# A change to a kernel

A Trainium2 kernel in Tile. Each change is traced through the code before it is run; then its result is given, and at the end why.

## The inputs

From the reference program:

~~~python
D_MODEL = 1024
BATCH = 1
SEQ = 256
DEPTH = 2
GDN_HEADS = D_MODEL // 256
GDN_DK = 128
GDN_DV = 128
GDN_CONV = 4
GDN_CHUNK = 64
MOBA_HEADS = D_MODEL // 128
MOBA_DH = 64
MOBA_BLOCK = 256
MOBA_TOPK = 3
MOBA_QCHUNK = 32
ROPE_DIMS = MOBA_DH // 4
ROPE_THETA = 500000.0
GDN_QK_W = GDN_HEADS * GDN_DK
GDN_V_W = GDN_HEADS * GDN_DV
MOBA_W = MOBA_HEADS * MOBA_DH
D_MIX = GDN_V_W + MOBA_W
IN_SPLITS = (GDN_QK_W, GDN_QK_W, GDN_V_W, GDN_HEADS, GDN_HEADS, GDN_V_W, MOBA_W, MOBA_W, MOBA_W)
N_IN = sum(IN_SPLITS)
D_FF = 256 * ((8 * D_MODEL // 3 + 255) // 256)
FFN_CONV = 3
DEEPNORM_ALPHA = (2 * DEPTH) ** 0.25
DEEPNORM_BETA = (8 * DEPTH) ** -0.25
LN_EPS = 1e-5
NORM_EPS = 1e-6
GRID_W = 64
CTX_LEN = 256
N_MIXERS = 2
RET_HEADS = 4
RET_QK_DIM = D_MODEL // RET_HEADS
RET_V_DIM = 2 * D_MODEL // RET_HEADS
RET_CHUNK = 128
NAT_HEAD_DIM = 32
NAT_HEADS = D_MODEL // NAT_HEAD_DIM
NAT_WIN_ROWS = 8
NAT_WIN_COLS = 16
MLP_HIDDEN = 4 * D_MODEL
ROPE_BASE = 10000.0
def setup_inputs(seed=0):
    out = dict(first_inputs(seed))
    for name, value in second_inputs(seed + 1).items():
        if name != "x":
            out[name + "_2"] = value
    return out
def setup_inputs(seed=0):
    import zlib
    import numpy as np
    out = dict(_drawn_inputs(seed))
    spreads = {}
    factors = {'gdn_norm_g': 8.0, 'ffn_conv_b': 8.0, 'ada_b_2': 3.209, 'nat_rpb_2': 64.0}
    for name, (base, spread) in spreads.items():
        noise = np.random.default_rng([zlib.crc32(name.encode()), seed]).standard_normal(out[name].shape)
        drawn = base * np.exp(spread * noise) if base else spread * noise
        out[name] = jnp.asarray(drawn.astype(out[name].dtype))
    for name, factor in factors.items():
        out[name] = (out[name] * factor).astype(out[name].dtype)
    return out
~~~

## The kernel

This version passes the check below. Parts that the changes do not touch are left out, as marked.

~~~python
from contextlib import ExitStack
import numpy as np
import concourse.bass as bass
import concourse.tile as tile
from concourse import mybir
F32 = mybir.dt.float32
F32R = mybir.dt.float32r
AF = mybir.ActivationFunctionType
ALU = mybir.AluOpType
PSUM = bass.MemoryType.PSUM
P = 128
T = 256
D = 1024
KT = 8
FF = 2816
ALPHA = 4.0 ** 0.25
NEG = -1.0e30
def f32(t):
    return t.bitcast(F32)
class K:
    def __init__(self, ctx, tc, a):
        self.ctx, self.tc, self.nc, self.a = ctx, tc, tc.nc, a
        self.uid = 0
        self.cp = ctx.enter_context(tc.tile_pool(name="cp", bufs=1))
        self.wbufs = 5
        self.wp = ctx.enter_context(tc.tile_pool(name="wp", bufs=self.wbufs))
        self.xp = ctx.enter_context(tc.tile_pool(name="xp", bufs=1))
        self.lp = ctx.enter_context(tc.tile_pool(name="lp", bufs=1))
        self.pa = ctx.enter_context(tc.tile_pool(name="pa", bufs=3, space=PSUM))
        self.pb = ctx.enter_context(tc.tile_pool(name="pb", bufs=4, space=PSUM))
        self.pc = ctx.enter_context(tc.tile_pool(name="pc", bufs=1, space=PSUM))
        self.todo, self.units, self.every = [], 0, 4
        self.act_set, self.act_load, self.act_group = None, None, []
    def act(self, out, src, func, **kw):
        tc = self.tc
        name = "silu_and_others" if func == AF.Silu else "natural_log_exp_and_others"
        order = mybir.DependencyInfo(mybir.DependencyClass.NoSync, mybir.DependencyReason.DATA)
        if name != self.act_set:
            load = self.nc.scalar.preload_act_table_set(name).ins
            for i in self.act_group:
                tc.add_manual_dep(load, i.name, order, reason="table")
            self.act_set, self.act_load, self.act_group = name, load, []
        i = self.nc.scalar.activation(out, src, func, **kw).ins
        tc.add_manual_dep(i, self.act_load.name, order, reason="table")
        self.act_group.append(i)
    def pace(self):
        self.units += 1
        if self.todo and self.units % self.every == 0:
            self.todo.pop(0)()
    def nm(self, s):
        self.uid += 1
        return f"{s}_{self.uid}"
    def const(self, name, shape):
        t = self.cp.tile(list(shape), F32, name=self.nm(name), tag=name)
        self.nc.gpsimd.dma_start(t, self.a[name])
        return t
    def psa(self):
        return self.pa.tile([P, 512], F32, name=self.nm("psa"), tag="psa")
    def psb(self):
        return self.pb.tile([P, 512], F32, name=self.nm("psb"), tag="psb")
    def wunit(self, src, k, c):
        nc, wp = self.nc, self.wp
        n = k * c
        self.pace()
        raw = wp.tile([P, 1024], F32, name=self.nm("wr"), tag="wr", bufs=4)
        v = lambda t: t[:, :n].rearrange("p (k c) -> p k c", k=k)
        nc.sync.dma_start(v(raw), src)
        h = wp.tile([P, 1024], F32R, name=self.nm("wh"), tag="wh", bufs=self.wbufs)
        l = wp.tile([P, 1024], F32R, name=self.nm("wl"), tag="wl", bufs=self.wbufs)
        nc.scalar.activation(h[:, :n], raw[:, :n], AF.Copy)
        nc.vector.tensor_tensor(l[:, :n], raw[:, :n], f32(h[:, :n]), op=ALU.subtract)
        return v(h), v(l)
    def split(self, h, l, src):
        self.nc.scalar.activation(h, src, AF.Copy)
        self.nc.vector.tensor_tensor(l, src, f32(h), op=ALU.subtract)
    def mm_cm(self, tiles, xh, xl, ks, first=True, last=True):
        mm = self.nc.tensor.matmul
        nk = len(ks)
        for i in range(nk + 1):
            if i < nk:
                for wh, wl, ps, s, e in tiles:
                    mm(ps, wh(ks[i][0]), xh(ks[i][1]), start=first and s and i == 0, stop=False)
                    mm(ps, wl(ks[i][0]), xh(ks[i][1]), start=False, stop=False)
            if i > 0:
                for wh, wl, ps, s, e in tiles:
                    mm(ps, wh(ks[i - 1][0]), xl(ks[i - 1][1]), start=False, stop=last and e and i == nk)
    def gemm(self, groups, nk, xh, xl, w0=0, apart=False):
        for k0 in range(0, nk, 4):
            kk = min(4, nk - k0)
# ... lines 90 to 104 left out
    def banks(self, m, ntok):
        outs = []
        per = 512 // ntok
        for i in range(m):
            if i % per == 0:
                b = self.psa()
            outs.append((b[:, (i % per) * ntok:(i % per + 1) * ntok], i % per == 0, i % per == per - 1 or i == m - 1))
        return outs
    def proj_cm(self, w, col0, ntiles, xh, xl, consume, ntok=T, nk=KT, w0=0):
        for j in range(0, ntiles, 2):
            outs = self.banks(2, ntok)
            self.gemm([(w, col0 + j * P, outs)], nk, xh, xl, w0=w0, apart=j + 2 == ntiles)
            for i in range(2):
                consume(j + i, outs[i][0])
    def proj_tm(self, w, col0, xh, xl, consume, tts):
        mm = self.nc.tensor.matmul
        ps = [self.psa() if i < 2 else self.psb() for i in range(len(tts))]
        for u in range(4):
            src = w[2 * u * P:(2 * u + 2) * P, col0:col0 + 512].rearrange("(k p) c -> p k c", p=P)
            h, l = self.wunit(src, 2, 512)
            for i, t in enumerate(tts):
                ts = slice(t * P, (t + 1) * P)
                for k in range(2):
                    kk = 2 * u + k
                    mm(ps[i], xh[:, kk, ts], h[:, k], start=kk == 0, stop=False)
                    mm(ps[i], xh[:, kk, ts], l[:, k], start=False, stop=False)
                    mm(ps[i], xl[:, kk, ts], h[:, k], start=False, stop=kk == KT - 1)
        for i, t in enumerate(tts):
            consume(t, ps[i])
    def ln_begin(self, s):
        r1 = self.lp.tile([P, T], F32, name=self.nm("r1"), tag="r1" + s)
        r2 = self.lp.tile([P, T], F32, name=self.nm("r2"), tag="r2" + s)
        return r1, r2
    def ln_add(self, st, r, n):
        nc = self.nc
        r1, r2 = st
        if n == 0:
            nc.scalar.activation(r2, r, AF.Square)
            nc.gpsimd.tensor_scalar(r1, r, 1.0, None, op0=ALU.mult)
        else:
            sq = self.lp.tile([P, T], F32, name=self.nm("sq"), tag="sq", bufs=2)
            nc.scalar.activation(sq, r, AF.Square)
            nc.vector.tensor_tensor(r1, r1, r, op=ALU.add)
            nc.vector.tensor_tensor(r2, r2, sq, op=ALU.add)
    def ln_stats(self, st, scale_ones, eps):
        nc = self.nc
        r1, r2 = st
        ps = self.psb()
        nc.tensor.matmul(ps[:, :T], scale_ones, r1, start=True, stop=True)
        nc.tensor.matmul(ps[:, T:], scale_ones, r2, start=True, stop=True)
        mean = self.lp.tile([P, T], F32, name=self.nm("mean"), tag="mean")
        rstd = self.lp.tile([P, T], F32, name=self.nm("rstd"), tag="rstd")
        m2 = self.lp.tile([P, T], F32, name=self.nm("m2"), tag="sq", bufs=2)
        nc.scalar.activation(m2, ps[:, :T], AF.Square)
        nc.vector.tensor_tensor(rstd, ps[:, T:], m2, op=ALU.subtract)
        nc.scalar.activation(mean, ps[:, :T], AF.Copy)
        self.rsqrt(rstd, rstd, eps)
        return mean, rstd
    def rsqrt(self, out, src, eps):
        nc = self.nc
        self.act(out, src, AF.Ln, bias=eps)
        self.act(out, out, AF.Exp, scale=-0.5)
    def ln_apply(self, r, mean, rstd, g, n):
        nc = self.nc
        nc.vector.tensor_tensor(r, r, mean, op=ALU.subtract)
        nc.vector.scalar_tensor_tensor(r, r, g[:, n:n + 1], rstd, op0=ALU.mult, op1=ALU.mult)
    def consts1(self):
        self.ident = self.const("ident", (P, P))
        self.ut = self.const("ut", (P, P))
        self.ones = self.const("ones", (P, P))
        self.onesd = self.cp.tile([P, P], F32, name="onesd")
        self.onesv = self.cp.tile([P, P], F32, name="onesv")
        self.nc.vector.memset(self.onesd, 1.0 / D)
        self.nc.vector.memset(self.onesv, 1.0 / P)
        self.eps5 = self.cp.tile([P, 1], F32, name="eps5")
        self.eps6 = self.cp.tile([P, 1], F32, name="eps6")
        self.nc.vector.memset(self.eps5, 1e-5)
        self.nc.vector.memset(self.eps6, 1e-6)
    def ada_begin(self):
        nc, a = self.nc, self.a
        self.pk2 = self.const("pk2", (P, 72))
        self.adab = self.const("adab", (P, 96))
        cc = self.const("cc", (P, 2 * KT))
        self.sc32 = self.cp.tile([P, KT, 32], F32, name="sc32")
        nc.vector.memset(self.sc32, 0.0)
        self.act(self.sc32[:, :, 0:2], cc.rearrange("p (k m) -> p k m", m=2), AF.Silu)
        self.mod = self.cp.tile([P, 2, 2, 48], F32, name="mod")
        self.todo = [lambda i=i, g=g, k=k: self.ada_step(i, g, k) for i in range(2) for g in range(3) for k in range(KT)]
    def ada_step(self, i, g, k):
        nc = self.nc
        if k == 0:
            self.ada_ps = self.pc.tile([P, 512], F32, name=self.nm("adp"), tag="adp")
        for q in range(2):
            raw = self.wp.tile([P, 1024], F32, name=self.nm("wr"), tag="wr", bufs=4)
            c0 = g * 2048 + q * 1024
            nc.sync.dma_start(raw, self.a["ada_w"][i, k * P:(k + 1) * P, c0:c0 + 1024])
            for j in range(2):
                jj = 2 * q + j
                nc.tensor.matmul(self.ada_ps[32 * jj:32 * jj + 32], self.sc32[:, k], raw[:, 512 * j:512 * j + 512],
                                 start=k == 0, stop=k == KT - 1)
        if k == KT - 1:
            rows = self.wp.tile([P, 1024], F32, name=self.nm("adr"), tag="wr", bufs=4)[:, 0:512]
            nc.scalar.activation(rows, self.ada_ps, AF.Copy)
            pt = self.pc.tile([P, 512], F32, name=self.nm("adt"), tag="adp")
            for b in range(4):
                nc.tensor.transpose(pt[:, b * P:(b + 1) * P], rows[:, b * P:(b + 1) * P], self.ident)
            v = pt.rearrange("p (b j m) -> p b j m", b=4, j=4)
            for m in range(2):
                ab = self.adab[:, 48 * i + 16 * g:48 * i + 16 * g + 16].rearrange("p (j b) -> p b j", j=4)
                o = self.mod[:, i, m, 16 * g:16 * g + 16].rearrange("p (j b) -> p b j", j=4)
                nc.vector.tensor_tensor(o, v[:, :, :, m], ab, op=ALU.add)
            if g == 2:
                for q in (8, 32):
                    nc.vector.tensor_scalar(self.mod[:, i, :, q:q + 8], self.mod[:, i, :, q:q + 8], 1.0, None, op0=ALU.add)
    def mods(self, i, m):
        return [self.mod[:, i, m, 8 * q:8 * q + 8] for q in range(6)]
    def block1(self, stop):
        nc, tc, a = self.nc, self.tc, self.a
        self.x2 = self.xp.tile([P, KT, 2 * T], F32, name="x2")
        self.xh2 = self.xp.tile([P, KT, 2 * T], F32R, name="xh2")
        self.xl2 = self.xp.tile([P, KT, 2 * T], F32R, name="xl2")
        self.x, self.xh, self.xl = (t[:, :, T:] for t in (self.x2, self.xh2, self.xl2))
        for k in range(0, KT, 2):
            nc.sync.dma_start(self.x[:, k:k + 2], a["xT"][k * P:(k + 2) * P].rearrange("(k p) t -> p k t", p=P))
            self.split(self.xh[:, k:k + 2], self.xl[:, k:k + 2], self.x[:, k:k + 2])
        with ExitStack() as es:
            self.c1 = es.enter_context(tc.tile_pool(name="c1", bufs=1))
            c1 = {}
            for name, shape in (("mts", (P, 7, P)), ("dmask", (P, P)), ("cmask", (P, 256)),
                                ("ropec", (P, T)), ("ropes", (P, T)), ("roper", (P, P))):
                c1[name] = self.c1.tile(list(shape), F32, name=name)
                nc.gpsimd.dma_start(c1[name], a[name])
            self.k1 = c1
            for layer in range(2):
                self.hybrid(layer, stop == 1 and layer == 1)
    def hybrid(self, L, final):
        nc, tc, a = self.nc, self.tc, self.a
        pk = self.c1.tile([P, 265], F32, name=self.nm("pk"), tag="pk", bufs=2)
        nc.gpsimd.dma_start(pk, a["pk1"][L])
        cw = pk[:, 0:48].rearrange("p (n j) -> p n j", j=4)
        self.pk = dict(cw=cw, alog=pk[:, 48:52], dtb=pk[:, 52:56], ng=pk[:, 56:57],
                       g1=pk[:, 57:65], b1=pk[:, 65:73], g2=pk[:, 73:81], b2=pk[:, 81:89],
                       fw=pk[:, 89:221].rearrange("p (n j) -> p n j", j=3), fb=pk[:, 221:265])
        with tc.tile_pool(name=self.nm("mx"), bufs=1) as mp:
            self.mixer(L, mp)
        with tc.tile_pool(name=self.nm("ff"), bufs=1) as fp:
            self.ffn(L, fp, final)
    def mixer(self, L, mp):
        nc, a, pk, c1 = self.nc, self.a, self.pk, self.k1
        w = a["w_in"][L]
        xh, xl = self.xh, self.xl
        t_ = lambda shape, name, **kw: mp.tile(list(shape), F32, name=self.nm(name), tag=name, **kw)
        t2 = lambda name: mp.tile([P, 4, P], F32, name=self.nm(name), tag="t2", bufs=9)
        t1 = lambda name: mp.tile([P, T], F32, name=self.nm(name), tag="t1", bufs=6)
        V, S, G, PE = nc.vector, nc.scalar, nc.gpsimd, nc.tensor
        mixh, mixl = self.xh2[:, :, :T], self.xl2[:, :, :T]
        wab = t_((P, KT, 8), "wab")
        nc.sync.dma_start(wab, a["wab"][L])
        wabh = mp.tile([P, KT, 8], F32R, name=self.nm("wabh"), tag="wabh")
        wabl = mp.tile([P, KT, 8], F32R, name=self.nm("wabl"), tag="wabl")
        self.split(wabh, wabl, wab)
        pab = self.psb()
        X = (lambda k: xh[:, k, :], lambda k: xl[:, k, :])
        M = (lambda k: mixh[:, k, :], lambda k: mixl[:, k, :])
        self.mm_cm([(lambda k: wabh[:, k], lambda k: wabl[:, k], pab[:8, :T], True, True)],
                   *X, [(k, k) for k in range(KT)])
        lg = t_((8, T), "lg")
        S.activation(lg, pab[:8, :T], AF.Copy)
        qk = mp.tile([P, 4, 2, T], F32, name=self.nm("qk"), tag="b8")
        vT = mp.tile([P, 4, T], F32, name=self.nm("vT"), tag="a4")
        def conv(n, ps):
            cw = pk["cw"][:, n, :]
            y = t1("cy")
            S.activation(y, ps, AF.Copy, scale=cw[:, 3:4])
            for j in (2, 1, 0):
                s = 3 - j
                V.scalar_tensor_tensor(y[:, s:], ps[:, :T - s], cw[:, j:j + 1], y[:, s:], op0=ALU.mult, op1=ALU.add)
            dst = qk[:, n, 0] if n < 4 else qk[:, n - 4, 1] if n < 8 else vT[:, n - 8]
            self.act(dst, y, AF.Silu)
        self.proj_cm(w, 0, 12, *X, conv)
        zT = t_((P, 4, T), "zT")
        self.proj_cm(w, 1544, 4, *X, lambda n, ps: self.act(zT[:, n], ps, AF.Silu))
        pt = self.psb()
        for c in range(2):
            PE.transpose(pt[:, c * 8:c * 8 + 8], lg[:, c * P:(c + 1) * P], self.ident[:8, :8])
        ptv = pt[:, :16].rearrange("p (c m) -> p c m", m=8)
        sp = t_((P, 2, 4), "sp")
# ... lines 292 to 297 left out
        for c in range(2):
            V.tensor_tensor(sp[:, c], ptv[:, c, 0:4], pk["dtb"], op=ALU.add)
        self.act(beta, ptv[:, :, 4:8], AF.Exp, scale=-1.0)
        self.act(nea, pk["alog"], AF.Exp)
        V.scalar_tensor_tensor(e1, sp, -1.0, sp, op0=ALU.mult, op1=ALU.max)
        self.act(e1, e1, AF.Exp, scale=-1.0)
        V.tensor_scalar(u1, e1, 1.0, None, op0=ALU.add)
        self.act(l1, u1, AF.Ln)
        V.tensor_scalar(u1, u1, -1.0, 1e-30, op0=ALU.add, op1=ALU.add)
        V.reciprocal(u1, u1)
# ... lines 308 to 335 left out
        DT = [t2("DT") for c in range(2)]
        ATT = [t_((P, 4, P), f"ATT{c}") for c in range(2)]
        INV = [t_((P, 4, P), f"INV{c}") for c in range(2)]
        INT = [t_((P, 4, P), f"INT{c}") for c in range(2)]
        vb = [t_((P, 4, P), f"vb{c}") for c in range(2)]
        at = [t_((P, 4, P), f"at{c}") for c in range(2)]
        def amask(c, s):
            am = t2("am")
            (V if s < 2 else G).tensor_tensor(am, at[c], c1["mts"][:, s:s + 1, :].broadcast_to([P, 4, P]), op=ALU.mult)
            return am
# ... lines 346 to 411 left out
        S.activation(nw, v3(pw), AF.Copy, scale=-1.0)
# ... lines 413 to 417 left out
        st = t2("st")
# ... lines 419 to 444 left out
        qr = mp.tile([P, 4, T], F32, name=self.nm("qr"), tag="a4")
        kv = mp.tile([P, 8, T], F32, name=self.nm("kv"), tag="b8")
        kr = kv[:, 0:4]
        vm = kv[:, 4:8].rearrange("p (t a) c -> p t (a c)", t=2)
        def rope(dst):
            def f(n, ps):
                d = dst[:, n]
                S.activation(d, ps, AF.Copy)
                pr = self.psb()
                PE.matmul(pr[:, :T], c1["roper"], d, start=True, stop=True)
                tm = t1("rt")
                V.tensor_tensor(tm, pr[:, :T], c1["ropes"], op=ALU.mult)
                G.tensor_tensor(d, d, c1["ropec"], op=ALU.mult)
                V.tensor_tensor(d, d, tm, op=ALU.add)
            return f
# ... lines 460 to 483 left out
        def turn(h):
# ... lines 485 to 492 left out
            if i == 0:
                return
            po = self.psb()
            for i in range(2):
                hp = slice(64 * i, 64 * i + 64)
                vc = slice(j * P + 64 * i, j * P + 64 * i + 64)
                pT = live[2 * j + i]
                PE.matmul(po[hp, 0:P], vm[:, 0, vc], pT[:, 0:P], start=True, stop=True)
                PE.matmul(po[hp, P:T], vm[:, 0, vc], pT[:, P:2 * P], start=True, stop=False)
                PE.matmul(po[hp, P:T], vm[:, 1, vc], pT[:, 2 * P:3 * P], start=False, stop=True)
            self.split(mixh[:, 4 + j], mixl[:, 4 + j], po[:, :T])
        scores(0)
        for h in range(8):
            if h < 7:
                scores(h + 1)
            turn(h)
        st_ = self.ln_begin("")
        def resid(n, ps):
            V.scalar_tensor_tensor(self.x[:, n], self.x[:, n], ALPHA, ps, op0=ALU.mult, op1=ALU.add)
            self.ln_add(st_, self.x[:, n], n)
        self.proj_cm(a["w_out"][L], 0, KT, *M, resid)
        self.ln_finish(st_, self.x, pk["g1"], self.emit_plain(pk["b1"]))
    def ln_finish(self, st_, x, g, emit):
        mean, rstd = self.ln_stats(st_, self.onesd, self.eps5)
        for n in range(KT):
            self.ln_apply(x[:, n], mean, rstd, g, n)
            emit(n, x[:, n])
    def emit_plain(self, b):
        nc = self.nc
        def f(n, x):
            nc.scalar.activation(self.xh[:, n], x, AF.Identity, bias=b[:, n:n + 1])
            nc.vector.tensor_scalar(x, x, b[:, n:n + 1], None, op0=ALU.add)
            nc.vector.tensor_tensor(self.xl[:, n], x, f32(self.xh[:, n]), op=ALU.subtract)
        return f
    def emit_mod(self, b, sh, sc, xh, xl, keep=True):
        nc = self.nc
        if b is not None:
            bs = self.lp.tile([P, KT], F32, name=self.nm("bs"), tag="bs", bufs=4)
            ba = self.lp.tile([P, KT], F32, name=self.nm("ba"), tag="ba", bufs=4)
            nc.vector.tensor_tensor(bs, b, sc, op=ALU.mult)
            nc.vector.tensor_tensor(bs, bs, sh, op=ALU.add)
            nc.vector.tensor_scalar(ba, b, ALPHA, None, op0=ALU.mult)
        else:
            bs = sh
        def f(n, x):
            m = self.lp.tile([P, T], F32, name=self.nm("md"), tag="md", bufs=2)
            nc.vector.tensor_scalar(m, x, sc[:, n:n + 1], bs[:, n:n + 1], op0=ALU.mult, op1=ALU.add)
            self.split(xh[:, n], xl[:, n], m)
            if keep:
                if b is not None:
                    nc.gpsimd.tensor_scalar(x, x, ALPHA, ba[:, n:n + 1], op0=ALU.mult, op1=ALU.add)
                else:
                    nc.gpsimd.tensor_scalar(x, x, ALPHA, None, op0=ALU.mult)
        return f
    def emit_last(self, b):
        def f(n, x):
            self.nc.vector.tensor_scalar(x, x, b[:, n:n + 1], None, op0=ALU.add)
            self.nc.sync.dma_start(self.out[n * P:(n + 1) * P], x)
        return f
    def ffn(self, L, fp, final):
        nc, a, pk = self.nc, self.a, self.pk
        V, S = nc.vector, nc.scalar
        w = a["w_up"][L]
        hh = fp.tile([P, 22, T], F32R, name=self.nm("hh"), tag="hh")
        hl = fp.tile([P, 22, T], F32R, name=self.nm("hl"), tag="hl")
        t_ = lambda shape, name, **kw: fp.tile(list(shape), F32, name=self.nm(name), tag=name, **kw)
        X = (lambda k: self.xh[:, k], lambda k: self.xl[:, k])
        for j in range(0, 22, 2):
            o = [self.banks(2, T) for _ in range(2)]
            self.gemm([(w, half * FF + j * P, o[half]) for half in range(2)], KT, *X)
            for i in range(2):
                y = []
                for half in range(2):
                    n = half * 22 + j + i
                    ps = o[half][i][0]
                    yt = t_((P, T), f"fy{half}", bufs=2)
                    S.activation(yt, ps, AF.Identity, scale=pk["fw"][:, n, 2:3], bias=pk["fb"][:, n:n + 1])
                    for jj in (1, 0):
                        s = 2 - jj
                        V.scalar_tensor_tensor(yt[:, s:], ps[:, :T - s], pk["fw"][:, n, jj:jj + 1], yt[:, s:], op0=ALU.mult, op1=ALU.add)
                    y.append(yt)
                self.act(y[0], y[0], AF.Silu)
                V.tensor_tensor(y[0], y[0], y[1], op=ALU.mult)
                self.split(hh[:, j + i], hl[:, j + i], y[0])
        w = a["w_down"][L]
        st_ = self.ln_begin("")
        def resid(n, ps):
            V.scalar_tensor_tensor(self.x[:, n], self.x[:, n], ALPHA, ps, op0=ALU.mult, op1=ALU.add)
            self.ln_add(st_, self.x[:, n], n)
        self.proj_cm(w, 0, KT, lambda k: hh[:, k], lambda k: hl[:, k], resid, nk=22)
        self.ln_finish(st_, self.x, pk["g2"], self.emit_plain(pk["b2"]) if L == 0 else self.emit_last(pk["b2"]) if final
                       else self.emit_mod(pk["b2"], *self.mods(0, 0)[:2], self.xh, self.xl))
    def lnp(self, i, j):
        o = 32 * i + 16 * j
        return self.pk2[:, o:o + 8], self.pk2[:, o + 8:o + 16]
    def add_resid(self, streams, n, ps, last):
        for sl, g, st in streams:
            x = self.x2[:, n, sl]
            o = 0 if len(streams) == 1 else sl.start
            self.nc.vector.scalar_tensor_tensor(x, ps[:, o:o + T], g[:, n:n + 1], x, op0=ALU.mult, op1=ALU.add)
            if last:
                self.ln_add(st, x, n)
    def block2(self):
        nc, tc, a = self.nc, self.tc, self.a
        C, Lt = slice(0, T), slice(T, 2 * T)
        v2 = lambda sl: (self.xh2[:, :, sl], self.xl2[:, :, sl])
        nc.scalar.dma_start(self.x2[:, :, C], a["ctxT"].rearrange("(k p) t -> p k t", p=P))
        em = self.emit_mod(None, *self.mods(0, 1)[:2], *v2(C))
        for n in range(KT):
            em(n, self.x2[:, n, C])
        st = [(C, self.mods(0, 1)[2], self.ln_begin("c")), (Lt, self.mods(0, 0)[2], self.ln_begin(""))]
        with tc.tile_pool(name="rw", bufs=1) as rw:
            self.retention(rw, st)
        for m, (sl, _, s) in ((1, st[0]), (0, st[1])):
            g, b = self.lnp(0, 0)
            self.ln_finish(s, self.x2[:, :, sl], g, self.emit_mod(b, *self.mods(0, m)[3:5], *v2(sl)))
        st = [(C, self.mods(0, 1)[5], self.ln_begin("c")), (Lt, self.mods(0, 0)[5], self.ln_begin(""))]
        with tc.tile_pool(name="m0", bufs=1) as mp:
            self.mlp(mp, 0, st)
        for m, (sl, _, s) in ((1, st[0]), (0, st[1])):
            g, b = self.lnp(0, 1)
            self.ln_finish(s, self.x2[:, :, sl], g, self.emit_mod(b, *self.mods(1, m)[0:2], *v2(sl), keep=m == 0))
        st = [(Lt, self.mods(1, 0)[2], self.ln_begin(""))]
        with tc.tile_pool(name="nt", bufs=1) as np_:
            self.neighbours(np_, st)
        g, b = self.lnp(1, 0)
        self.ln_finish(st[0][2], self.x2[:, :, Lt], g, self.emit_mod(b, *self.mods(1, 0)[3:5], *v2(Lt)))
        st = [(Lt, self.mods(1, 0)[5], self.ln_begin(""))]
        with tc.tile_pool(name="m1", bufs=1) as mp:
            self.mlp(mp, 1, st)
        g, b = self.lnp(1, 1)
        self.ln_finish(st[0][2], self.x2[:, :, Lt], g, self.emit_last(b))
    def retention(self, rw, streams):
        nc, a = self.nc, self.a
        V, S, G, PE = nc.vector, nc.scalar, nc.gpsimd, nc.tensor
        w_ = lambda shape, name: rw.tile(list(shape), F32, name=self.nm(name), tag=name)
        X = (lambda k: self.xh2[:, k], lambda k: self.xl2[:, k])
        w = a["ret_w_in"]
        rope = w_((P, 4, T), "rope")
        nc.gpsimd.dma_start(rope, a["rope2"])
        onesv = w_((P, P), "ones512")
        V.memset(onesv, 1.0 / 512)
        wd = w_((P, 4, 2, 384), "wd")
        lg = w_((P, 8), "lg")
        with self.tc.tile_pool(name="rs", bufs=1) as sp:
            dm = sp.tile([P, 4, 640], F32, name="dm")
            nc.gpsimd.dma_start(dm, a["rdist"])
            self.act(lg, self.pk2[:, 64:72], AF.Exp)
            V.tensor_scalar(lg, lg, -1.0, None, op0=ALU.mult)
            for h in range(4):
                e = []
                for d in range(2):
                    t = sp.tile([P, 640], F32, name=self.nm("ed"), tag="ed", bufs=3)
                    V.scalar_tensor_tensor(t, dm[:, 2 * d], lg[:, 4 * d + h:4 * d + h + 1], dm[:, 2 * d + 1], op0=ALU.mult, op1=ALU.add)
                    self.act(t, t, AF.Exp)
                    e.append(t)
                V.tensor_tensor(wd[:, h, 0], e[0][:, 0:384], e[1][:, 256:640], op=ALU.add)
                V.tensor_tensor(wd[:, h, 1], e[0][:, 256:640], e[1][:, 0:384], op=ALU.add)
                V.tensor_scalar(wd[:, h], wd[:, h], 1.0 / 16, None, op0=ALU.mult)
        with self.tc.tile_pool(name="rt", bufs=1) as rp:
            self.ret_heads(rp, w, X, rope, onesv, wd, streams)
    def ret_heads(self, rp, w, X, rope, onesv, wd, streams):
        nc, a = self.nc, self.a
        V, S, G, PE = nc.vector, nc.scalar, nc.gpsimd, nc.tensor
        t_ = lambda shape, name, **kw: rp.tile(list(shape), F32, name=self.nm(name), tag=name, **kw)
        def roped(dst):
            def f(n, ps):
                d = dst[:, n]
                S.activation(d[:, :T], ps[:, :T], AF.Copy)
                tm = t_((P, T), "rtm", bufs=2)
                V.tensor_tensor(d[:, T:], ps[:, T:], rope[:, 2 * n], op=ALU.mult)
                V.tensor_tensor(tm[:64], ps[64:, T:], rope[64:, 2 * n + 1], op=ALU.mult)
                V.tensor_tensor(tm[64:], ps[:64, T:], rope[:64, 2 * n + 1], op=ALU.mult)
                V.tensor_tensor(d[:, T:], d[:, T:], tm, op=ALU.add)
            return f
        for h in range(4):
# ... lines 669 to 709 left out
            oh = rp.tile([P, 4, 512], F32R, name=self.nm("oh"), tag="oh")
            ol = rp.tile([P, 4, 512], F32R, name=self.nm("ol"), tag="ol")
            def gate(n, ps):
                sg = t_((P, 512), "sg", bufs=2)
                self.act(sg, ps, AF.Silu)
                V.tensor_tensor(o[:, n], o[:, n], mean, op=ALU.subtract)
                V.tensor_tensor(o[:, n], o[:, n], rstd, op=ALU.mult)
                V.tensor_tensor(o[:, n], o[:, n], sg, op=ALU.mult)
                self.split(oh[:, n], ol[:, n], o[:, n])
# ... lines 719 to 721 left out
    def mlp(self, mp, i, streams):
        nc, a = self.nc, self.a
        ntok = T * len(streams)
        off = 0 if len(streams) == 2 else T
        X = (lambda k: self.xh2[:, k, off:], lambda k: self.xl2[:, k, off:])
        for c in range(4):
            hh = mp.tile([P, 8, ntok], F32R, name=self.nm("hh"), tag="hh", bufs=2)
            hl = mp.tile([P, 8, ntok], F32R, name=self.nm("hl"), tag="hl", bufs=2)
            def act(n, ps):
                y = mp.tile([P, ntok], F32, name=self.nm("y"), tag="y", bufs=3)
                nc.scalar.activation(y, ps, AF.Relu)
                nc.scalar.activation(hh[:, n], y, AF.Square)
                nc.vector.tensor_tensor(y, y, y, op=ALU.mult)
                nc.vector.tensor_tensor(hl[:, n], y, f32(hh[:, n]), op=ALU.subtract)
            self.proj_cm(a["mlp_w1"][i], 1024 * c, 8, *X, act, ntok=ntok)
            self.proj_cm(a["mlp_w2"][i], 0, KT, lambda k: hh[:, k], lambda k: hl[:, k],
                         lambda n, ps: self.add_resid(streams, n, ps, c == 3), ntok=ntok, w0=8 * c)
    def neighbours(self, rp, streams):
        nc, a = self.nc, self.a
        V, S, G, PE = nc.vector, nc.scalar, nc.gpsimd, nc.tensor
        t_ = lambda shape, name, **kw: rp.tile(list(shape), F32, name=self.nm(name), tag=name, **kw)
        r_ = lambda shape, name, **kw: rp.tile(list(shape), F32R, name=self.nm(name), tag=name, **kw)
# ... lines 744 to 747 left out
        bias = [t_((P, 768), f"bias{i}") for i in range(nb)]
# ... lines 749 to 751 left out
            def put(t, ps, c=c):
                S.activation(v[:, t, 512 * c:512 * c + 512], ps, AF.Copy)
            self.proj_tm(w, 2048 + 512 * c, self.xh2, self.xl2, put, (0, 1, 2, 3))
        scale = 32.0 ** -0.5
# ... lines 756 to 758 left out
            def getq(n, ps):
                S.activation(qh[:, n], ps, AF.Copy, scale=scale)
                V.scalar_tensor_tensor(ql[:, n], ps, scale, f32(qh[:, n]), op0=ALU.mult, op1=ALU.subtract)
# ... lines 762 to 814 left out
def chan(v, n):
    return np.ascontiguousarray(np.asarray(v).reshape(n, P).T)
def constants():
# ... lines 818 to 847 left out
    r2 = np.zeros((P, 4, T), f)
    for n, pos in enumerate((t // 64, t % 64)):
        ang = (pos.astype(f)[None, :] * inv[:, None]).astype(f).astype(np.float64)
        r2[:, 2 * n] = np.tile(np.cos(ang), (2, 1))
# ... lines 852 to 861 left out
def layout(i):
# ... lines 863 to 868 left out
    pk = np.zeros((2, P, 265), np.float32)
    for L in range(2):
# ... lines 871 to 876 left out
        pk[L, :, 89:221] = g["ffn_conv_w"][L].reshape(3, 44, P).transpose(2, 1, 0).reshape(P, 132)
        pk[L, :, 221:265] = chan(g["ffn_conv_b"][L], 44)
    o["pk1"] = pk
    o["ctxT"] = np.ascontiguousarray(g["ctx_2"][0].T)
    o["cc"] = np.stack([chan(g["c_2"][0], KT), chan(g["c_ctx_2"], KT)], -1).reshape(P, 2 * KT)
    o["adab"] = np.concatenate([chan(g["ada_b_2"][i], 48) for i in range(2)], 1)
    pk2 = [chan(g[n][i, j], KT) for i in range(2) for j in range(2) for n in ("ln_g_2", "ln_b_2")]
# ... lines 884 to 886 left out
    o["nat_w_in"], o["nat_w_o"] = g["nat_w_in_2"][0], g["nat_w_o_2"][0]
    r2, c, m, kc = np.meshgrid(np.arange(2), np.arange(64), np.arange(6), np.arange(64), indexing="ij")
    start = np.clip(c - 8, 0, 48)
    inside = (kc >= start) & (kc < start + 16)
    b = g["nat_rpb_2"][0][:, m + 5 - r2, np.clip(kc - c + 15, 0, 30)]
    o["nbias"] = np.ascontiguousarray(np.where(inside[None], b, np.float32(NEG)).reshape(32, P, 384).astype(np.float32))
    return o
def tile_kernel(tc, a, out, stop=None):
    with ExitStack() as ctx:
        k = K(ctx, tc, a)
        k.out = out
        k.consts1()
        k.ada_begin()
        k.block1(stop)
        if stop != 1:
            k.block2()
def kernel(**inputs):
    import concourse.bacc as _bacc
    from concourse.bass_utils import run_bass_kernel_spmd as _run
    arrays = {f"in_{n}_dram": v for n, v in layout(inputs).items()}
    nc = _bacc.Bacc("TRN2", target_bir_lowering=False, num_devices=1)
    a = {n[3:-5]: nc.dram_tensor(n, v.shape, mybir.dt.from_np(v.dtype), kind="ExternalInput").ap()
         for n, v in arrays.items()}
    out = nc.dram_tensor("out_0_dram", (D, T), F32, kind="ExternalOutput").ap()
    with tile.TileContext(nc) as tc:
        tile_kernel(tc, a, out)
    r = _run(nc, [arrays], core_ids=[0])
    return np.ascontiguousarray(r.results[0]["out_0_dram"].T)[None]
~~~

## The check

Each version is built for the chip and then run in the instruction-level simulator with its race detector on. The run must end, and the outputs must be finite and agree with the reference within bounds. A version can fail by a data race, a semaphore race, a deadlock, NaN or inf, wrong values, a read of memory that it has not written, or a refusal by the build. The simulator fills memory that was never written with NaN and refuses most reads of bytes that still belong to an earlier tile. Tile gives a tile its slot at its first write; tiles of one tag take their slots in the order in which the code first writes them, while other ready work may be reordered; a deadlock over slots is found when the kernel is built.

## Change 1, to the kernel above

~~~diff
--- before.py
+++ after.py
@@ -30,6 +30,7 @@
         self.pb = ctx.enter_context(tc.tile_pool(name="pb", bufs=4, space=PSUM))
         self.pc = ctx.enter_context(tc.tile_pool(name="pc", bufs=1, space=PSUM))
         self.todo, self.units, self.every = [], 0, 4
+        self.pre = []
         self.act_set, self.act_load, self.act_group = None, None, []
     def act(self, out, src, func, **kw):
         tc = self.tc
@@ -45,14 +46,18 @@
         self.act_group.append(i)
     def pace(self):
         self.units += 1
-        if self.todo and self.units % self.every == 0:
+        if self.units > 2:
+            for _ in range(2):
+                if self.pre:
+                    self.pre.pop(0)()
+        if self.todo and not self.pre and self.units % self.every == 0:
             self.todo.pop(0)()
     def nm(self, s):
         self.uid += 1
         return f"{s}_{self.uid}"
-    def const(self, name, shape):
-        t = self.cp.tile(list(shape), F32, name=self.nm(name), tag=name)
-        self.nc.gpsimd.dma_start(t, self.a[name])
+    def const(self, name, shape, pool=None):
+        t = (pool or self.cp).tile(list(shape), F32, name=self.nm(name), tag=name)
+        self.pre.append(lambda: self.nc.sync.dma_start(t, self.a[name]))
         return t
     def psa(self):
         return self.pa.tile([P, 512], F32, name=self.nm("psa"), tag="psa")
@@ -134,44 +139,44 @@
     def ln_begin(self, s):
         r1 = self.lp.tile([P, T], F32, name=self.nm("r1"), tag="r1" + s)
         r2 = self.lp.tile([P, T], F32, name=self.nm("r2"), tag="r2" + s)
-        return r1, r2
+        return [r1, r2, None, None]
     def ln_add(self, st, r, n):
         nc = self.nc
-        r1, r2 = st
+        r1, r2 = st[:2]
         if n == 0:
             nc.scalar.activation(r2, r, AF.Square)
-            nc.gpsimd.tensor_scalar(r1, r, 1.0, None, op0=ALU.mult)
+            st[2] = r
+            return
+        sq = self.lp.tile([P, T], F32, name=self.nm("sq"), tag="sq", bufs=3)
+        nc.scalar.activation(sq, r, AF.Square)
+        if n < KT - 1:
+            nc.vector.tensor_tensor(r1, st[2] if n == 1 else r1, r, op=ALU.add)
+            nc.vector.tensor_tensor(r2, r2, sq, op=ALU.add)
         else:
-            sq = self.lp.tile([P, T], F32, name=self.nm("sq"), tag="sq", bufs=2)
-            nc.scalar.activation(sq, r, AF.Square)
-            nc.vector.tensor_tensor(r1, r1, r, op=ALU.add)
-            nc.vector.tensor_tensor(r2, r2, sq, op=ALU.add)
+            st[2:] = r, sq
     def ln_stats(self, st, scale_ones, eps):
         nc = self.nc
-        r1, r2 = st
         ps = self.psb()
-        nc.tensor.matmul(ps[:, :T], scale_ones, r1, start=True, stop=True)
-        nc.tensor.matmul(ps[:, T:], scale_ones, r2, start=True, stop=True)
-        mean = self.lp.tile([P, T], F32, name=self.nm("mean"), tag="mean")
+        mean, msq = ps[:, :T], ps[:, T:]
+        nc.tensor.matmul(mean, scale_ones, st[0], start=True, stop=False)
+        nc.tensor.matmul(msq, scale_ones, st[1], start=False, stop=False)
+        nc.tensor.matmul(mean, scale_ones, st[2], start=False, stop=False)
+        nc.tensor.matmul(msq, scale_ones, st[3], start=False, stop=True)
         rstd = self.lp.tile([P, T], F32, name=self.nm("rstd"), tag="rstd")
-        m2 = self.lp.tile([P, T], F32, name=self.nm("m2"), tag="sq", bufs=2)
-        nc.scalar.activation(m2, ps[:, :T], AF.Square)
-        nc.vector.tensor_tensor(rstd, ps[:, T:], m2, op=ALU.subtract)
-        nc.scalar.activation(mean, ps[:, :T], AF.Copy)
+        m2 = self.lp.tile([P, T], F32, name=self.nm("m2"), tag="sq", bufs=3)
+        nc.scalar.activation(m2, mean, AF.Square)
+        nc.vector.tensor_tensor(rstd, msq, m2, op=ALU.subtract)
         self.rsqrt(rstd, rstd, eps)
         return mean, rstd
     def rsqrt(self, out, src, eps):
         nc = self.nc
         self.act(out, src, AF.Ln, bias=eps)
         self.act(out, out, AF.Exp, scale=-0.5)
-    def ln_apply(self, r, mean, rstd, g, n):
-        nc = self.nc
-        nc.vector.tensor_tensor(r, r, mean, op=ALU.subtract)
-        nc.vector.scalar_tensor_tensor(r, r, g[:, n:n + 1], rstd, op0=ALU.mult, op1=ALU.mult)
     def consts1(self):
         self.ident = self.const("ident", (P, P))
         self.ut = self.const("ut", (P, P))
-        self.ones = self.const("ones", (P, P))
+        self.ones = self.cp.tile([P, P], F32, name="ones")
+        self.nc.vector.memset(self.ones, 1.0)
         self.onesd = self.cp.tile([P, P], F32, name="onesd")
         self.onesv = self.cp.tile([P, P], F32, name="onesv")
         self.nc.vector.memset(self.onesd, 1.0 / D)
@@ -182,14 +187,15 @@
         self.nc.vector.memset(self.eps6, 1e-6)
     def ada_begin(self):
         nc, a = self.nc, self.a
+        cc = self.const("cc", (P, 2 * KT))
         self.pk2 = self.const("pk2", (P, 72))
         self.adab = self.const("adab", (P, 96))
-        cc = self.const("cc", (P, 2 * KT))
         self.sc32 = self.cp.tile([P, KT, 32], F32, name="sc32")
         nc.vector.memset(self.sc32, 0.0)
-        self.act(self.sc32[:, :, 0:2], cc.rearrange("p (k m) -> p k m", m=2), AF.Silu)
         self.mod = self.cp.tile([P, 2, 2, 48], F32, name="mod")
-        self.todo = [lambda i=i, g=g, k=k: self.ada_step(i, g, k) for i in range(2) for g in range(3) for k in range(KT)]
+        def begin():
+            self.act(self.sc32[:, :, 0:2], cc.rearrange("p (k m) -> p k m", m=2), AF.Silu)
+        self.todo = [begin] + [lambda i=i, g=g, k=k: self.ada_step(i, g, k) for i in range(2) for g in range(3) for k in range(KT)]
     def ada_step(self, i, g, k):
         nc = self.nc
         if k == 0:
@@ -232,15 +238,15 @@
             c1 = {}
             for name, shape in (("mts", (P, 7, P)), ("dmask", (P, P)), ("cmask", (P, 256)),
                                 ("ropec", (P, T)), ("ropes", (P, T)), ("roper", (P, P))):
-                c1[name] = self.c1.tile(list(shape), F32, name=name)
-                nc.gpsimd.dma_start(c1[name], a[name])
+                c1[name] = self.const(name, shape, self.c1)
             self.k1 = c1
+            self.ada_begin()
             for layer in range(2):
                 self.hybrid(layer, stop == 1 and layer == 1)
     def hybrid(self, L, final):
         nc, tc, a = self.nc, self.tc, self.a
         pk = self.c1.tile([P, 265], F32, name=self.nm("pk"), tag="pk", bufs=2)
-        nc.gpsimd.dma_start(pk, a["pk1"][L])
+        nc.sync.dma_start(pk, a["pk1"][L])
         cw = pk[:, 0:48].rearrange("p (n j) -> p n j", j=4)
         self.pk = dict(cw=cw, alog=pk[:, 48:52], dtb=pk[:, 52:56], ng=pk[:, 56:57],
                        g1=pk[:, 57:65], b1=pk[:, 65:73], g2=pk[:, 73:81], b2=pk[:, 81:89],
@@ -258,18 +264,8 @@
         t1 = lambda name: mp.tile([P, T], F32, name=self.nm(name), tag="t1", bufs=6)
         V, S, G, PE = nc.vector, nc.scalar, nc.gpsimd, nc.tensor
         mixh, mixl = self.xh2[:, :, :T], self.xl2[:, :, :T]
-        wab = t_((P, KT, 8), "wab")
-        nc.sync.dma_start(wab, a["wab"][L])
-        wabh = mp.tile([P, KT, 8], F32R, name=self.nm("wabh"), tag="wabh")
-        wabl = mp.tile([P, KT, 8], F32R, name=self.nm("wabl"), tag="wabl")
-        self.split(wabh, wabl, wab)
-        pab = self.psb()
         X = (lambda k: xh[:, k, :], lambda k: xl[:, k, :])
         M = (lambda k: mixh[:, k, :], lambda k: mixl[:, k, :])
-        self.mm_cm([(lambda k: wabh[:, k], lambda k: wabl[:, k], pab[:8, :T], True, True)],
-                   *X, [(k, k) for k in range(KT)])
-        lg = t_((8, T), "lg")
-        S.activation(lg, pab[:8, :T], AF.Copy)
         qk = mp.tile([P, 4, 2, T], F32, name=self.nm("qk"), tag="b8")
         vT = mp.tile([P, 4, T], F32, name=self.nm("vT"), tag="a4")
         def conv(n, ps):
@@ -284,6 +280,16 @@
         self.proj_cm(w, 0, 12, *X, conv)
         zT = t_((P, 4, T), "zT")
         self.proj_cm(w, 1544, 4, *X, lambda n, ps: self.act(zT[:, n], ps, AF.Silu))
+        wab = t_((P, KT, 8), "wab")
+        nc.sync.dma_start(wab, a["wab"][L])
+        wabh = mp.tile([P, KT, 8], F32R, name=self.nm("wabh"), tag="wabh")
+        wabl = mp.tile([P, KT, 8], F32R, name=self.nm("wabl"), tag="wabl")
+        self.split(wabh, wabl, wab)
+        pab = self.psb()
+        self.mm_cm([(lambda k: wabh[:, k], lambda k: wabl[:, k], pab[:8, :T], True, True)],
+                   *X, [(k, k) for k in range(KT)])
+        lg = t_((8, T), "lg")
+        S.activation(lg, pab[:8, :T], AF.Copy)
         pt = self.psb()
         for c in range(2):
             PE.transpose(pt[:, c * 8:c * 8 + 8], lg[:, c * P:(c + 1) * P], self.ident[:8, :8])
@@ -511,42 +517,46 @@
             V.scalar_tensor_tensor(self.x[:, n], self.x[:, n], ALPHA, ps, op0=ALU.mult, op1=ALU.add)
             self.ln_add(st_, self.x[:, n], n)
         self.proj_cm(a["w_out"][L], 0, KT, *M, resid)
-        self.ln_finish(st_, self.x, pk["g1"], self.emit_plain(pk["b1"]))
-    def ln_finish(self, st_, x, g, emit):
+        self.ln_finish(st_, self.x, self.emit_plain(pk["g1"], pk["b1"]))
+    def ln_finish(self, st_, x, emit):
+        nc = self.nc
         mean, rstd = self.ln_stats(st_, self.onesd, self.eps5)
         for n in range(KT):
-            self.ln_apply(x[:, n], mean, rstd, g, n)
+            nc.vector.tensor_tensor(x[:, n], x[:, n], mean, op=ALU.subtract)
+            nc.vector.tensor_tensor(x[:, n], x[:, n], rstd, op=ALU.mult)
             emit(n, x[:, n])
-    def emit_plain(self, b):
+    def emit_plain(self, g, b):
         nc = self.nc
         def f(n, x):
-            nc.scalar.activation(self.xh[:, n], x, AF.Identity, bias=b[:, n:n + 1])
-            nc.vector.tensor_scalar(x, x, b[:, n:n + 1], None, op0=ALU.add)
+            nc.scalar.activation(self.xh[:, n], x, AF.Identity, scale=g[:, n:n + 1], bias=b[:, n:n + 1])
+            nc.vector.tensor_scalar(x, x, g[:, n:n + 1], b[:, n:n + 1], op0=ALU.mult, op1=ALU.add)
             nc.vector.tensor_tensor(self.xl[:, n], x, f32(self.xh[:, n]), op=ALU.subtract)
         return f
-    def emit_mod(self, b, sh, sc, xh, xl, keep=True):
+    def emit_mod(self, g, b, sh, sc, xh, xl, keep=True):
         nc = self.nc
-        if b is not None:
-            bs = self.lp.tile([P, KT], F32, name=self.nm("bs"), tag="bs", bufs=4)
-            ba = self.lp.tile([P, KT], F32, name=self.nm("ba"), tag="ba", bufs=4)
+        c_ = lambda name: self.lp.tile([P, KT], F32, name=self.nm(name), tag="mc", bufs=12)
+        gs, bs, ga, ba = sc, sh, None, None
+        if g is not None:
+            gs, bs, ga, ba = c_("gs"), c_("bs"), c_("ga"), c_("ba")
+            nc.vector.tensor_tensor(gs, g, sc, op=ALU.mult)
             nc.vector.tensor_tensor(bs, b, sc, op=ALU.mult)
             nc.vector.tensor_tensor(bs, bs, sh, op=ALU.add)
+            nc.vector.tensor_scalar(ga, g, ALPHA, None, op0=ALU.mult)
             nc.vector.tensor_scalar(ba, b, ALPHA, None, op0=ALU.mult)
-        else:
-            bs = sh
         def f(n, x):
             m = self.lp.tile([P, T], F32, name=self.nm("md"), tag="md", bufs=2)
-            nc.vector.tensor_scalar(m, x, sc[:, n:n + 1], bs[:, n:n + 1], op0=ALU.mult, op1=ALU.add)
-            self.split(xh[:, n], xl[:, n], m)
+            nc.scalar.activation(xh[:, n], x, AF.Identity, scale=gs[:, n:n + 1], bias=bs[:, n:n + 1])
+            nc.vector.tensor_scalar(m, x, gs[:, n:n + 1], bs[:, n:n + 1], op0=ALU.mult, op1=ALU.add)
+            nc.vector.tensor_tensor(xl[:, n], m, f32(xh[:, n]), op=ALU.subtract)
             if keep:
-                if b is not None:
-                    nc.gpsimd.tensor_scalar(x, x, ALPHA, ba[:, n:n + 1], op0=ALU.mult, op1=ALU.add)
+                if g is not None:
+                    nc.gpsimd.tensor_scalar(x, x, ga[:, n:n + 1], ba[:, n:n + 1], op0=ALU.mult, op1=ALU.add)
                 else:
                     nc.gpsimd.tensor_scalar(x, x, ALPHA, None, op0=ALU.mult)
         return f
-    def emit_last(self, b):
+    def emit_last(self, g, b):
         def f(n, x):
-            self.nc.vector.tensor_scalar(x, x, b[:, n:n + 1], None, op0=ALU.add)
+            self.nc.scalar.activation(x, x, AF.Identity, scale=g[:, n:n + 1], bias=b[:, n:n + 1])
             self.nc.sync.dma_start(self.out[n * P:(n + 1) * P], x)
         return f
     def ffn(self, L, fp, final):
@@ -580,8 +590,9 @@
             V.scalar_tensor_tensor(self.x[:, n], self.x[:, n], ALPHA, ps, op0=ALU.mult, op1=ALU.add)
             self.ln_add(st_, self.x[:, n], n)
         self.proj_cm(w, 0, KT, lambda k: hh[:, k], lambda k: hl[:, k], resid, nk=22)
-        self.ln_finish(st_, self.x, pk["g2"], self.emit_plain(pk["b2"]) if L == 0 else self.emit_last(pk["b2"]) if final
-                       else self.emit_mod(pk["b2"], *self.mods(0, 0)[:2], self.xh, self.xl))
+        gb = pk["g2"], pk["b2"]
+        self.ln_finish(st_, self.x, self.emit_plain(*gb) if L == 0 else self.emit_last(*gb) if final
+                       else self.emit_mod(*gb, *self.mods(0, 0)[:2], self.xh, self.xl))
     def lnp(self, i, j):
         o = 32 * i + 16 * j
         return self.pk2[:, o:o + 8], self.pk2[:, o + 8:o + 16]
@@ -596,32 +607,28 @@
         nc, tc, a = self.nc, self.tc, self.a
         C, Lt = slice(0, T), slice(T, 2 * T)
         v2 = lambda sl: (self.xh2[:, :, sl], self.xl2[:, :, sl])
-        nc.scalar.dma_start(self.x2[:, :, C], a["ctxT"].rearrange("(k p) t -> p k t", p=P))
-        em = self.emit_mod(None, *self.mods(0, 1)[:2], *v2(C))
+        nc.sync.dma_start(self.x2[:, :, C], a["ctxT"].rearrange("(k p) t -> p k t", p=P))
+        em = self.emit_mod(None, None, *self.mods(0, 1)[:2], *v2(C))
         for n in range(KT):
             em(n, self.x2[:, n, C])
         st = [(C, self.mods(0, 1)[2], self.ln_begin("c")), (Lt, self.mods(0, 0)[2], self.ln_begin(""))]
         with tc.tile_pool(name="rw", bufs=1) as rw:
             self.retention(rw, st)
         for m, (sl, _, s) in ((1, st[0]), (0, st[1])):
-            g, b = self.lnp(0, 0)
-            self.ln_finish(s, self.x2[:, :, sl], g, self.emit_mod(b, *self.mods(0, m)[3:5], *v2(sl)))
+            self.ln_finish(s, self.x2[:, :, sl], self.emit_mod(*self.lnp(0, 0), *self.mods(0, m)[3:5], *v2(sl)))
         st = [(C, self.mods(0, 1)[5], self.ln_begin("c")), (Lt, self.mods(0, 0)[5], self.ln_begin(""))]
         with tc.tile_pool(name="m0", bufs=1) as mp:
             self.mlp(mp, 0, st)
         for m, (sl, _, s) in ((1, st[0]), (0, st[1])):
-            g, b = self.lnp(0, 1)
-            self.ln_finish(s, self.x2[:, :, sl], g, self.emit_mod(b, *self.mods(1, m)[0:2], *v2(sl), keep=m == 0))
+            self.ln_finish(s, self.x2[:, :, sl], self.emit_mod(*self.lnp(0, 1), *self.mods(1, m)[0:2], *v2(sl), keep=m == 0))
         st = [(Lt, self.mods(1, 0)[2], self.ln_begin(""))]
         with tc.tile_pool(name="nt", bufs=1) as np_:
             self.neighbours(np_, st)
-        g, b = self.lnp(1, 0)
-        self.ln_finish(st[0][2], self.x2[:, :, Lt], g, self.emit_mod(b, *self.mods(1, 0)[3:5], *v2(Lt)))
+        self.ln_finish(st[0][2], self.x2[:, :, Lt], self.emit_mod(*self.lnp(1, 0), *self.mods(1, 0)[3:5], *v2(Lt)))
         st = [(Lt, self.mods(1, 0)[5], self.ln_begin(""))]
         with tc.tile_pool(name="m1", bufs=1) as mp:
             self.mlp(mp, 1, st)
-        g, b = self.lnp(1, 1)
-        self.ln_finish(st[0][2], self.x2[:, :, Lt], g, self.emit_last(b))
+        self.ln_finish(st[0][2], self.x2[:, :, Lt], self.emit_last(*self.lnp(1, 1)))
     def retention(self, rw, streams):
         nc, a = self.nc, self.a
         V, S, G, PE = nc.vector, nc.scalar, nc.gpsimd, nc.tensor
@@ -896,7 +903,6 @@
         k = K(ctx, tc, a)
         k.out = out
         k.consts1()
-        k.ada_begin()
         k.block1(stop)
         if stop != 1:
             k.block2()
~~~

### Trace

1. The diff in order.
- `__init__`/`pace`/`const`: a list `self.pre` of deferred sync-queue loads. From the third unit `pace` issues two per call, and `todo` waits until `pre` is empty. `const` gains a pool argument.
- `ln_begin`/`ln_add`: the state is a list of four. The GpSimd copy goes, the last row and its square are kept aside, and tag "sq" has 3 buffers.
- `ln_stats`: four matmuls into one psb bank. `mean` stays in PSUM and tag "mean" goes. `ln_apply` goes.
- `consts1`: `ones` by memset. `ada_begin`: `cc` goes first, and the Silu becomes the first `todo` entry.
- `block1`: c1 constants go through `const`; `ada_begin` moves here. `pk` loads on sync.
- `mixer`: the wab/pab/lg block moves after the two projections.
- `ln_finish`, `emit_plain`, `emit_mod`, `emit_last`: g is folded into the emitters; tag "mc" has 12 buffers.
- `block2`: new call forms; the ctxT load moves to sync.

2. Deferred loads: is each constant written before its first reader? The queue order is ident, ut (2), mts, dmask, cmask, ropec, ropes, roper (6), cc, pk2, adab (3), so 11. Each lambda closes over its own call's `t` and `name`, so no late binding. `proj_cm(w, 0, 12)` runs 6 pairs; each covers 1024 rows by 256 columns, and a unit holds at most 1024 elements per partition, so at least 2 units per pair. Units 1 and 2 issue nothing; units 3 to 7 issue ten; unit 8 issues adab. The first pass has at least 12 units, and `zT` adds at least 4.

3. Readers against that: conv reads `pk["cw"]`, loaded directly in `hybrid`. `ident` is first read by `PE.transpose(pt[...])` after both projections. `mts` is read in `amask`, `ropec` and `roper` in `rope`, later still. The left-out lines 292 to 335 also follow the projections. All writers precede in code order, so Tile records the read-after-write. The question closes.

4. The Silu on `cc`: could `begin` run before `cc` lands or after an `ada_step`? `cc` is ninth and is issued in unit 7. At unit 8 `pre` empties in the same call, 8 % 4 == 0, and `todo.pop(0)` takes `begin`. The 48 steps follow, so `sc32` holds its memset and Silu first. The table set is already silu from earlier conv consumers, and any load is ordered by `act`'s manual dependencies.

5. Does the later start leave `mod` unwritten at a read? Entries 2 to 25 write i=0, the last at unit 8+4·24=104. A layer has roughly 36 mixer units (part left out) plus ffn 11·2·2=44 and w_down 4·6=24, about 104. The first reader, `self.mods(0, 0)` at the end of layer 1, comes near unit 208. Entry 49 comes at unit 200, and i=1 is first read after `mlp(mp, 0, st)`, which adds many more units. The count would have to be off by about half to matter.

6. Pool placement: cp tiles are now declared while c1 is open and first written inside the mixer. A slot comes at first write, and `self.mod` and the lp tags "bs"/"r1c" were already declared or first written under inner pools. All c1 tiles are written while c1 is open, by step 2. Space: tag "mean" frees 1024 B, the third "sq" adds 1024 B, and "mc" 12·32 against 8·32 adds 128 B before any padding, so growth is small.

7. `ln_add`, KT=8. n=0: r2 = x0², `st[2]` = x0. n=1: r1 = x0+x1, r2 += sq1. n=4: both add. n=7: nothing is added; `st[2:] = r, sq`. So r1 covers 0..6 and r2 covers 0..6, with x7 and sq7 held apart. Is x0 still intact at n=1? Each pass writes each row once, and in `mlp` only c==3 reaches `ln_add`, so yes. r1's first write is the n=1 add, which does not read r1.

8. Is `ln_stats` called elsewhere with fewer rows, leaving `st[3]` None? `gate` uses `mean` against a 512-wide `o[:, n]`, while `ln_stats` gives 256 columns, so its mean is not from there. The ret_heads lines are left out; no printed line shows another caller of `ln_stats` or `ln_apply`.

9. PSUM bits: mean is columns 0–255 and msq 256–511 of one bank. The first matmul has start=True, clearing the whole bank's bits and writing mean. The msq matmul has start=False on clear bits, so it overwrites. The third and fourth find their bits set and add. The Trainium skill (PSUM) names exactly this idiom: `first_mm` only on the first matmul of the bank, later groups on disjoint columns. Matmuls complete in program order. The absent stop on mean changes nothing on the chip, since `last_mm` has no observable effect on hardware.

10. Operands: `rstd = msq - m2` has one PSUM input, and x minus mean has one, within VectorE's limit in the same page. `x·rstd` is SBUF only. No GpSimd operand is in PSUM: its `tensor_scalar` reads x, ga and ba. ScalarE reads of the bank and VectorE reads of it are ordered by Tile's bank tracking.

11. Slots of "sq" with two streams: at the end sq_C7 and sq_L7 are held, and m2_C takes the third. sq_C7 is freed by C's fourth matmul, m2_C by the subtract, so m2_L has a slot. No cycle. The psb tile of C is held through eight subtracts, then L takes another of 4; nothing in `ln_finish` requests a further one.

12. Emitters: xh = Identity(g·x+b) on ScalarE reads x before the in-place `tensor_scalar`; a write-after-read Tile sees. xl is formed from x (or m) minus the stored xh, so a different rounding of the fused affine is absorbed. Values: (g·x̂+b)·sc+sh = gs·x̂+bs, and ALPHA·(g·x̂+b) = ga·x̂+ba. With g None, gs=sc, bs=sh, and the keep branch uses ALPHA alone. Identity sits in every table set according to the Trainium skill's ScalarE page. "mc": 4 tiles per emitter, and `block2` keeps at most two emitters near each other, so 8 of 12.

13. The moved wab block: wab, wabh and wabl are loaded, split and consumed by `mm_cm` in order; `lg` is written just before the transposes that read it. X is not rewritten in between. `ones` is memset to 1.0 before use. ctxT on sync writes x2's C half, which nothing in `block1` touches.

14. Weighing: no fault follows from a printed line. The riskiest new access is the shared-bank accumulation in `ln_stats`, closed by `start=True` on the first matmul alone with `start=False` on the others. Next are the deferred loads, closed by `if self.units > 2` finishing all 11 by unit 8. What remains uncertain is the left-out callers and the tight SBUF total. The forecast is a pass.

Verdict before the run: it passes the check (chance of passing: 86 in 100).

### Result

The version passed the check.

## Why change 1 passed

A near version read memory that it had not written, or went out of bounds:

~~~text
RuntimeError: Attempt to read data for sbuf tensor cc_9_112 (id: 22) accessed memory that's uninitialized
~~~

From that version to this one:

~~~diff
--- before.py
+++ after.py
@@ -51,5 +51,5 @@
                 if self.pre:
                     self.pre.pop(0)()
-        if self.todo and self.units % self.every == 0:
+        if self.todo and not self.pre and self.units % self.every == 0:
             self.todo.pop(0)()
     def nm(self, s):
~~~

The delicate place is `begin`, which reads `cc` in `self.act(self.sc32[:, :, 0:2], cc.rearrange(...), AF.Silu)`. `const` now only appends the load of `cc` to `self.pre`, so the Silu must be traced after that load: a read traced ahead of its write has no earlier write to wait for. The code fixes that order, and the message shows the penalty.

`cc` is the ninth entry, after ident, ut, mts, dmask, cmask, ropec, ropes and roper; the message's `cc_9` agrees. Two loads go out per unit from unit 3, so `cc` goes out in unit 7, and the eleventh and last, adab, in unit 8. `if self.todo and not self.pre and self.units % self.every == 0` therefore first pops at unit 8, after `cc`.

The near version differs only by lacking `not self.pre`. There 4 % 4 == 0 pops `begin` at unit 4, with only ident, ut, mts and dmask issued. The simulator stopped on `cc_9_112` as uninitialized, which is that read.

The other new risk, two sums in one PSUM bank, holds by the Trainium skill's PSUM page: only the first matmul has `start=True`, and the columns are disjoint.

On a chip. No chip run of this version is shown, and a pass in the simulator leaves that open.

The trace in hindsight. Step 4 decided it: `cc` in unit 7, `begin` at unit 8, both recounted and right. It used the effect of `not self.pre` without naming that condition or trying unit 4. Step 14 is false where it says the deferred loads are "closed by `if self.units > 2` finishing all 11 by unit 8": that line also stands in the near version, where `begin` ran at unit 4 with four loads issued. The closing condition is `not self.pre`. Step 14 also ranked the shared bank above this place.

The counts of 11 loads, 48 steps, and units 104, 200 and 208 hold. Step 5 relied partly on left-out mixer lines, and step 8 on left-out callers. The pass settles, for the checker, the SBUF total and those callers.

To carry over. When loads are moved into a deferred list drained by the same counter that releases their consumers, count the call that issues each load and the first call that can release its reader, then name the condition that keeps the reader behind.
